# A change to a kernel

A Trainium2 kernel in raw Bass. Each change is traced through the code before it is run; then its result is given, and at the end why.

## The inputs

From the reference program:

~~~python
D_MODEL = 1024
BATCH = 1
SEQ = 256
DEPTH = 2
GRID_W = 64
CTX_LEN = 256
N_MIXERS = 2
N_A_LAYERS = (DEPTH + 1) // 2
N_B_LAYERS = DEPTH // 2
D_FF = 2816
N_MOD = 9
EPS = 1e-6
ROPE_BASE = 10000.0
Q_BLOCK = 128
NEG_INF = -1e30
A_HEADS = 8
A_HEAD_DIM = 64
A_V_DIM = 2 * A_HEAD_DIM
A_QKV_COLS = 3 * A_HEADS * A_V_DIM
A_WIDTH = A_HEADS * A_V_DIM
B_Q_HEADS = 16
B_KV_HEADS = 4
B_HEAD_DIM = 64
B_GROUP = B_Q_HEADS // B_KV_HEADS
B_QKV_COLS = (B_Q_HEADS + 2 * B_KV_HEADS) * B_HEAD_DIM
B_WIDTH = B_Q_HEADS * B_HEAD_DIM
WINDOW = 128
BAND_BLOCK = 128
DEPTH_2 = 1
N_HEADS_DIL = 6
N_HEADS_MOBA = 6
N_HEADS_MEM = 4
N_HEADS_MIX = N_HEADS_DIL + N_HEADS_MOBA + N_HEADS_MEM
HEAD_DIM = D_MODEL // N_HEADS_MIX
W_DIL = N_HEADS_DIL * HEAD_DIM
W_MOBA = N_HEADS_MOBA * HEAD_DIM
W_MEM = N_HEADS_MEM * HEAD_DIM
MIX_WIDTH = W_DIL + W_MOBA + W_MEM
IN_WIDTH = 3 * W_DIL + 3 * W_MOBA + W_MEM
DIL_CONFIGS = ((128, 1), (512, 4), (2048, 16))
MOBA_BLOCK = 256
MOBA_TOPK = 3
def setup_inputs(seed=0):
    out = dict(first_inputs(seed))
    for name, value in second_inputs(seed + 1).items():
        if name != "x":
            out[name + "_2"] = value
    return out
def setup_inputs(seed=0):
    import zlib
    import numpy as np
    out = dict(_drawn_inputs(seed))
    spreads = {}
    factors = {'a_q_gain': 2.822,
     'a_k_gain': 2.705,
     'b_q_gain': 7.103,
     'b_k_gain': 7.031,
     'b_sink': 8.0,
     'qg_dil_2': 5.651,
     'kg_dil_2': 5.344,
     'qg_moba_2': 5.583,
     'kg_moba_2': 5.316,
     'qg_mem_2': 4.609,
     'kg_mem_2': 4.853,
     'g_memtok_2': 3.481,
     'og_dil_2': 15.614,
     'og_moba_2': 15.169,
     'og_mem_2': 20.372,
     'g_ffn_2': 11.875}
    for name, (base, spread) in spreads.items():
        noise = np.random.default_rng([zlib.crc32(name.encode()), seed]).standard_normal(out[name].shape)
        drawn = base * np.exp(spread * noise) if base else spread * noise
        out[name] = jnp.asarray(drawn.astype(out[name].dtype))
    for name, factor in factors.items():
        out[name] = (out[name] * factor).astype(out[name].dtype)
    return out
~~~

## The kernel

This version passes the check below. Parts that the changes do not touch are left out, as marked.

~~~python
from contextlib import ExitStack
import concourse.bass as bass
from concourse import mybir
F32 = mybir.dt.float32
F32R = mybir.dt.float32r
F16 = mybir.dt.float16
U32 = mybir.dt.uint32
ACT = mybir.ActivationFunctionType
ALU = mybir.AluOpType
AX_X = mybir.AxisListType.X
P = 128
D = 1024
KC = D // P
NT = 256
HALVES = 2
FC = 22
WO_T = 3
R = 4
AHEAD = 3
# ... lines 20 to 27 left out
STRIP = 32
# ... lines 29 to 33 left out
BATCH_MAX = 10
SIDE_ADDS = 4 * ADA_TILES
C_AT = 2 * (BATCH_MAX - 1)
# ... lines 37 to 44 left out
EARLY_CHUNKS = ROUTE_CHUNKS + SPREAD_GROUPS
# ... lines 46 to 57 left out
def stream_plan():
    at, first = 0, {}
# ... lines 60 to 65 left out
        first[name] = at
# ... lines 67 to 78 left out
def ring_plan():
    at, first = 0, {}
# ... lines 81 to 86 left out
        first[name] = at
# ... lines 88 to 93 left out
def split_at(t):
    return t - max(0, min(t, ADA_TO) - ADA_FROM)
# ... lines 96 to 98 left out
def program(nc, w_stream, x_in, mem_in, small_in, const_in, rope_in, fan_in, mask_in, bias_in, sub_in, gelu_dram, out):
    with ExitStack() as ctx:
        def sb(name, shape, at, dt=F32):
            return nc.alloc_sbuf_tensor_at(name, shape, dt, offset=at)
        def sem(name):
            return ctx.enter_context(nc.semaphore(name))
# ... lines 105 to 107 left out
        w_hi = sb("w_hi", [P, R, D], base + 16 * KB, F32R)
        w_lo = sb("w_lo", [P, R, D], base + 32 * KB, F32R)
        X = sb("X", [P, HALVES, KC, NT], base + 48 * KB)
        H = sb("H", [P, HALVES, 2, KC, NT], base + 64 * KB, F32R)
# ... lines 112 to 115 left out
        act_hi = sb("act_hi", [P, FC, 2 * NT], arena, F32R)
        act_lo = sb("act_lo", [P, FC, 2 * NT], arena + 44 * KB, F32R)
# ... lines 118 to 144 left out
        stage_raw = sb("stage_raw", [P, 2, 512], scratch)
        stage_sq = sb("stage_sq", [P, 2, 512], scratch + 4 * KB)
        stage_rs = sb("stage_rs", [P, 2, 512], scratch + 8 * KB)
        stage_y = sb("stage_y", [P, 2, 512], scratch + 12 * KB)
# ... lines 149 to 186 left out
        bank = [ctx.enter_context(nc.psum_tensor(f"bank{n}", [P, 512], F32)) for n in range(8)]
        in_loaded = sem("in_loaded")
        x_loaded = sem("x_loaded")
        rows_ready = sem("rows_ready")
        turned = sem("turned")
        mod_stored = sem("mod_stored")
        cs_ready = sem("cs_ready")
        mod_ready = sem("mod_ready")
# ... lines 195 to 200 stand in the diff
        sq_ready = sem("sq_ready")
        x_squared = sem("x_squared")
        x_added = sem("x_added")
        x_summed = sem("x_summed")
        sq_used = sem("sq_used")
        x_sq_ready = sem("x_sq_ready")
# ... lines 207 to 223 left out
        silu_done = sem("silu_done")
# ... lines 225 to 244 left out
        def h_ap(kind, c, halves):
            return H[:, :, kind, c, :] if halves == "LC" else H[:, "LC".index(halves), kind, c, :]
# ... lines 247 to 261 left out
        for name, halves, groups, src, (scale, shift), summed in (
                ("pre0", "LC", whole, x_src("LC"), modulated(0, 0, 1), False),
                ("mix_a", "LC", whole, x_src("LC"), modulated(0, 3, 4), True),
                ("post0", "LC", whole, x_src("LC"), modulated(0, 6, 7), True),
                ("pre1", "LC", whole, x_src("LC"), modulated(1, 0, 1), True),
                ("mix_b", "LC", whole, x_src("LC"), modulated(1, 3, 4), True),
# ... lines 268 to 289 left out
        def piece_count(u, m, half=None):
# ... lines 291 to 308 left out
        def next_splits(stage, u, m):
            per = WO_T if stage[:2] == "wo" else 1
# ... lines 311 to 329 left out
        PROJ = {
# ... lines 331 to 371 left out
        STRIPS = {"wi0": bank[4], "pair_a": bank[5], "wi1": bank[4], "wi2": bank[4]}
# ... lines 373 to 385 left out
        def wi_steps(engine, f, step, unrolled=False):
            n, last = hosts(f), FC // 2
# ... lines 388 to 421 left out
        def _(sp):
            for to, src in ((small[:, :], small_in), (consts[:, :, :], const_in)):
                sp.dma_start(to, src).then_inc(in_loaded, 16)
# ... lines 425 to 429 left out
            def load_tile(stage, at, i=0):
# ... lines 431 to 434 left out
                if not isinstance(i, int):
                    if is_ada(t):
                        sp.wait_ge(tile_used, t + 1 - R + R * i)
                    else:
                        sp.wait_ge(lo_ready, split_at(t) + 1 - R + R * i)
                elif t >= R:
                    if is_ada(t - R):
                        sp.wait_ge(tile_used, t + 1 - R)
                    else:
                        sp.wait_ge(lo_ready, split_at(t - R) + 1)
# ... lines 445 to 499 left out
        def _(act):
            chain = [0]
            def link(ins):
                chain[0] += 1
                ins.then_inc(act_chain, 1)
                act.wait_ge(act_chain, chain[0])
            def split(t, i=0, per=0):
                if isinstance(i, int):
                    t, per = t + per * i, 0
# ... lines 509 to 511 left out
                act.wait_ge(raw_loaded[s], 16 * (t // R + 1) + 16 * (per // R) * i)
                if t >= R or per:
                    act.wait_ge(tile_used, t - R + 1 + per * i)
                nc.scalar.activation(w_hi[:, s, :], raw[:, s, :], ACT.Copy).then_inc(hi_ready, 1)
            def batch_out(host):
                if host[:2] == "wi":
                    act.wait_ge(part_summed, groups_before(int(host[2:]) + 1))
                else:
                    act.wait_ge(tile_used, ada_first(HOSTED[host][-1]) + ADA_TILES)
# ... lines 521 to 556 left out
            def norm(name, before={}):
# ... lines 558 to 577 left out
                if n["summed"]:
                    act.wait_ge(x_sums_ready, sums_before(n["update"]) + 1)
# ... lines 580 to 583 left out
                else:
                    at = 0
                    for g, (chunks, size) in enumerate(n["groups"]):
                        for c in chunks:
# ... lines 588 to 590 left out
                            nc.scalar.activation(cols(stage_sq[:, at % 2, :], hv), n["src"](c), ACT.Square,
# ... lines 592 to 604 left out
            def squares(update, m, halves):
                act.wait_ge(x_done, piece_count(update, m, halves[0]))
                if m >= 3:
                    act.wait_ge(acc_ready, acc_count(update, min(m - 2, added_rows(update)[-1])))
                src = X[:, :, m, :] if halves == "LC" else X[:, "LC".index(halves), m, :]
                to = squares_of(m)[:, half_cols(halves)]
                nc.scalar.activation(to.rearrange("p (a n) -> p a n", a=2) if halves == "LC" else to, src, ACT.Square,
                                     scale=D ** -0.5).then_inc(x_sq_ready, 1)
            def rows_out(update, m, tiles):
                halves, n = UPDATES[update]
# ... lines 615 to 617 left out
                squares(update, m, halves if m < KC - n else "L")
            def ffn(f, halves, update):
# ... lines 620 to 622 left out
                    act.wait_ge(mem_loaded, 16)
                    ins = nc.scalar.activation(mem_squares[:, :, :], mem[:, :, :], ACT.Square, scale=D ** -0.5)
                    ins.then_inc(mem_sq, 1)
                link(nc.scalar.activation(tiny[:, 8:9], tiny[:, 0:1], ACT.Silu))
                def chunks(i, side, done):
                    for jj in range(2):
                        t = t0 + 2 * jj
# ... lines 630 to 638 stand in the diff
                                             ).then_inc(act_hi_ready, 1)
                    if f == 0 and isinstance(i, int) and i == 0:
                        act.wait_ge(mem_sums, 1)
                        nc.scalar.activation(mem_rs[:, :], bank[6][:, 0:NT], ACT.Sqrt, bias=tiny[:, 0:1]
                                             ).then_inc(mem_root, 1)
                        link(nc.scalar.activation(tiny[:, 8:9], tiny[:, 0:1], ACT.Silu))
                wi_steps(act, f, chunks)
                root_table()
                for m in range(KC):
                    rows_out(update, m, next_splits(f"wo{f}", update, m))
            def project(stage, early=None):
# ... lines 650 to 660 left out
                for k, t in enumerate(tiles):
                    w = width(t["halves"])
                    if stage != "qkv_b" or k + AHEAD < len(tiles):
                        split(t0 + k + AHEAD)
                    if early and k == len(tiles) - 1:
                        early(0)
                    act.wait_ge(tile_used, t0 + k + 1)
# ... lines 668 to 673 left out
                    ins = nc.scalar.activation(stage_raw[:, k % 2, 0:w], proj_bank(k)[:, 0:w], ACT.Copy)
# ... lines 675 to 690 left out
            def attend_a():
                def exps(u):
                    p, q = units_a[u]
                    lo, hi = unit_keys("pair_a", q)
# ... lines 695 to 702 left out
                def copies(u):
                    p, q = units_a[u]
                    lo, hi = unit_keys("pair_a", q)
# ... lines 706 to 727 left out
                last = len(units_a)
# ... lines 729 to 750 left out
            def attention(pair):
                plan = PAIRS[pair]
                units, per = plan["units"], plan["per"]
                def exps(u):
                    p, q = units[u]
                    lo, hi = unit_keys(pair, q)
# ... lines 757 to 768 left out
                def copies(u):
                    p, q = units[u]
                    lo, hi = unit_keys(pair, q)
# ... lines 772 to 858 left out
            nc.scalar.activation(H[:, 1, 0, :, :], mem[:, :, :], ACT.Copy).then_inc(mem_split, 1)
# ... lines 860 to 882 left out
            def gelu_out(i, q, first=False, at=0):
                act.wait_ge(tile_used, t0 + at + q + 1 + R * i)
# ... lines 885 to 931 left out
            def hi_of(c, b):
                act.wait_ge(of("peer", "w_ready"), c + 1)
                nc.scalar.activation(pw_hi[:, b, :], pw[:, b, :], ACT.Copy).then_inc(of("peer", "w_hi"), 1)
# ... lines 935 to 938 left out
            def early_v(i, q, last):
                if not (last and q == R - 1):
                    act.wait_ge(tile_used, t1 + q + R * i)
# ... lines 942 to 953 left out
            for b in range(2):
                split(t2 + b + AHEAD)
                act.wait_ge(tile_used, t2 + b + 1)
                gelu_of(EARLY_CHUNKS + b, b)
                hi_of(EARLY_CHUNKS + b, b)
            def two_chunks(i):
                for b in range(2):
# ... lines 961 to 963 left out
                    act.wait_ge(tile_used, t + 1 + 4 * i)
                    gelu_of(c, b)
                    split(t + 1 + AHEAD, i, 4)
                    act.wait_ge(tile_used, t + 2 + 4 * i)
# ... lines 968 to 971 left out
            act.wait_ge(tile_used, N_RING)
# ... lines 973 to 976 left out
        def _(dve):
            chain = [0]
            def link(ins):
                chain[0] += 1
                ins.then_inc(dve_chain, 1)
                dve.wait_ge(dve_chain, chain[0])
            def split(t, i=0, per=0):
                if isinstance(i, int):
                    t, per = t + per * i, 0
# ... lines 986 to 988 left out
                dve.wait_ge(hi_ready, split_at(t) + 1 + per * i)
                nc.vector.tensor_tensor(w_lo[:, s, :], raw[:, s, :], w_hi[:, s, :].bitcast(F32), ALU.subtract
                                        ).then_inc(lo_ready, 1)
            def batch_store(host):
# ... lines 993 to 996 left out
                src = STRIPS[host][:, 0:8 * n].rearrange("p (j n v) -> p n j v", j=4, v=2)
                nc.vector.tensor_tensor(to, src, added[:, :, :, None].to_broadcast([P, n, 4, 2]), ALU.add
                                        ).then_inc(mod_stored, 1)
            def start_store(b):
                dve.wait_ge(turned, b + 1)
                to, added = modulation(0, len(ADA_ORDER))
                src = bank[6 + b][:, 0:16].rearrange("p (j n v) -> p n j v", j=4, v=2)
# ... lines 1004 to 1008 left out
            def norm(name, after={}):
# ... lines 1010 to 1012 left out
                def low(c):
# ... lines 1014 to 1027 left out
                            ins = nc.vector.scalar_tensor_tensor(out=cols(z_buf(c), hv), in0=n["src"](c),
                                                                 scalar=n["scale"](c, 0), in1=cols(rs, hv),
                                                                 op0=ALU.mult, op1=ALU.mult)
                        else:
                            ins = nc.vector.tensor_tensor(cols(z_buf(c), hv), n["src"](c), cols(rs, hv), ALU.mult)
# ... lines 1033 to 1039 left out
            def norm_by_halves(name, split_next, rest_of_update):
# ... lines 1041 to 1049 left out
                def low(step):
# ... lines 1051 to 1053 left out
                    nc.vector.tensor_tensor(H[:, half, 1, c, :], stage_y[:, c % 2, half_cols("LC"[half])],
                                            H[:, half, 0, c, :].bitcast(F32), ALU.subtract).then_inc(hl_ready, 1)
# ... lines 1056 to 1060 left out
                low(0)
                split(split_next[-1])
                z(2)
                low(1)
                rest_of_update()
                z(3)
                low(2)
                z(4)
                low(3)
                z(5)
                low(4)
                turn_rs(1)
                for step in range(6, 2 * KC):
                    z(step)
                    low(step - 1)
                low(2 * KC - 1)
            def update(m, half, src, gate):
                return nc.vector.scalar_tensor_tensor(out=X[:, half, m, :], in0=src, scalar=gate, in1=X[:, half, m, :],
                                                      op0=ALU.mult, op1=ALU.add)
            def add_squares(u, m):
                dve.wait_ge(x_sq_ready, piece_count(u, m))
                w = width(UPDATES[u][0])
                nc.vector.tensor_tensor(stage_sq[:, 0, 0:w], stage_sq[:, 0, 0:w], squares_of(m)[:, 0:w], ALU.add
                                        ).then_inc(acc_ready, 1)
            def late_rows(stage, u, half, gate, per):
                for m in range(KC - late(u), KC):
                    if half == "L":
                        dve.wait_ge(half_done, late_count(u, m))
                    else:
                        dve.wait_ge(tile_used, RING[stage] + per * (m + 1))
                    update(m, "LC".index(half), late_bank(u, m, half)[:, half_cols(half)],
                           gate(m, "LC".index(half))).then_inc(x_done, 1)
            def rows_out(stage, u, gate, per):
                halves, n = UPDATES[u]
                for m in range(KC):
                    for t in next_splits(stage, u, m)[0]:
                        split(t)
                    if m - 1 in added_rows(u):
# ... lines 1099 to 1106 stand in the diff
            def ffn(f, layer, which, halves, up):
                w = width(halves)
                t0, t1 = RING[f"wi{f}"], RING[f"wo{f}"]
                def side_tile(j, n):
                    before = groups_before(f)
                    dve.wait_ge(side_loaded[n % 2], 16 * (2 * before + n // 2 + 1) + 32 * j)
                    for k in range(2):
                        for v in range(2):
                            add = 4 * n + 2 * k + v
                            src, scale = ada_side[:, n % 2, k * 512:(k + 1) * 512], cs[:, 2 * n + k, C_AT + v:C_AT + v + 1]
                            if add >= 2:
                                dve.wait_ge(side_added, SIDE_ADDS * before + add - 1 + SIDE_ADDS * j)
                                ins = nc.vector.scalar_tensor_tensor(out=part[:, v, :], in0=src, scalar=scale,
                                                                     in1=part[:, v, :], op0=ALU.mult, op1=ALU.add)
                            else:
                                if not (isinstance(j, int) and before + j == 0):
                                    dve.wait_ge(part_summed, before + j)
                                ins = nc.vector.tensor_scalar(part[:, v, :], src, scale, None, ALU.mult)
                            ins.then_inc(side_added, 1)
                def chunks(i, side, done):
                    for jj in range(2):
# ... lines 1128 to 1144 stand in the diff
                            side_tile(side, 2 * jj + 1)
                    if f == 0 and isinstance(i, int) and i == 0:
                        dve.wait_ge(mem_root, 1)
                        link(nc.vector.reciprocal(mem_rs[:, :], mem_rs[:, :]))
                        for c in range(KC):
                            ins = nc.vector.scalar_tensor_tensor(out=mem[:, c, :], in0=mem[:, c, :],
                                                                 scalar=sm("g_mem", c), in1=mem_rs[:, :],
# ... lines 1152 to 1169 left out
            def project(stage, early=None):
# ... lines 1171 to 1178 left out
                def scaled(k):
# ... lines 1180 to 1185 left out
                    to = stage_y[:, y % 2, 0:w] if t["rope"] else dest(t)
                    nc.vector.scalar_tensor_tensor(out=to, in0=stage_raw[:, k % 2, 0:w], scalar=sm(t["gain"]), in1=rs,
                                                   op0=ALU.mult, op1=ALU.mult).then_inc(of(stage, "y_ready"), 1)
                def second(k):
# ... lines 1190 to 1196 left out
                    src = bank[4 + z % 2][:, 0:w]
# ... lines 1198 to 1259 left out
            def attend_a():
                def maxima(u):
                    p, q = units_a[u]
                    lo, hi = unit_keys("pair_a", q)
# ... lines 1264 to 1271 left out
                def weigh(u):
                    p, q = units_a[u]
                    lo, hi = unit_keys("pair_a", q)
# ... lines 1275 to 1283 left out
                def o_squares(p):
                    dve.wait_ge(of("pair_a", "o_sq"), p + 1)
                    nc.vector.tensor_reduce(o_sums[:, p, :], stage_sq[:, p % 2, :].rearrange("p (q e) -> p q e", q=4),
                                            AX_X, ALU.add).then_inc(of("pair_a", "o_summed"), 1)
# ... lines 1288 to 1301 left out
                def low(c):
# ... lines 1303 to 1309 left out
                last = len(units_a)
# ... lines 1311 to 1342 left out
            def attention(pair):
                plan = PAIRS[pair]
                units, per = plan["units"], plan["per"]
                def maxima(u):
                    p, q = units[u]
                    lo, hi = unit_keys(pair, q)
# ... lines 1349 to 1356 left out
                    for c in range(2):
                        src = bank[2 * b + c][:, 0:n]
                        head = 2 * p + c
                        if pair == "pair_b":
                            add, least = mask[:, q, :], sm("sink", head)
                        else:
                            add = bias[:, head, q, :] if head < 12 else zeros[:, 0:NT]
# ... lines 1364 to 1371 left out
                def weigh(u):
                    p, q = units[u]
                    lo, hi = unit_keys(pair, q)
# ... lines 1375 to 1385 left out
                def low(p):
# ... lines 1387 to 1417 left out
            nc.vector.tensor_reduce(strip_sum[:, :], ident.rearrange("p (n w) -> p w n", w=STRIP)[:, 0:C_AT + 2, :], AX_X,
                                    ALU.add).then_inc(cs_ready, 1)
# ... lines 1420 to 1427 left out
            def first_norm():
# ... lines 1429 to 1440 left out
                def low(c):
# ... lines 1442 to 1526 left out
            def route_low(n):
                t = RING["peer"] + AHEAD + n
                if n == 0 or n - 1 not in own_lows:
                    dve.wait_ge(lo_ready, split_at(t))
# ... lines 1531 to 1595 left out
            dve.wait_ge(lo_ready, split_at(RING["peer"] + ROUTE_CHUNKS + AHEAD))
            def onehots(i, q, first):
# ... lines 1598 to 1601 left out
                for n in range(TOKENS_PER_GROUP):
                    nc.vector.tensor_scalar(spread2[:, q % 2, n, :], iota16[:, :], idx_T[:, 1, bass.ds(tok + n, 1)], None,
                                            ALU.is_equal)
                    for part in range(2):
                        gate = idx_T[:, 2, bass.ds(tok + n, 1)] if part == 0 else gate_lo[:, bass.ds(tok + n, 1)]
# ... lines 1607 to 1617 left out
            def weight(c, b, src):
                nc.vector.tensor_tensor(pw[:, b, :], src, G[:, c, :], ALU.mult).then_inc(of("peer", "w_ready"), 1)
            def weight_low(c, b):
                dve.wait_ge(of("peer", "w_hi"), c + 1)
                nc.vector.tensor_tensor(pw_lo[:, b, :], pw[:, b, :], pw_hi[:, b, :].bitcast(F32), ALU.subtract
                                        ).then_inc(of("peer", "w_lo"), 1)
# ... lines 1624 to 1656 left out
            dve.wait_ge(tile_used, N_RING)
# ... lines 1658 to 1660 left out
            for c in range(KC):
                dve.wait_ge(of("peer", "out_turned"), c - c % 2 + 2)
                nc.vector.tensor_tensor(X[:, 0, c, :], X[:, 0, c, :],
                                        bank[4 + c // 2][:, (c % 2) * NT:(c % 2 + 1) * NT], ALU.add).then_inc(of("peer", "out_ready"), 1)
        @block.gpsimd
        def _(pool):
            def norm_by_halves(name):
                n = NORMS[name]
                for step in range(2 * KC):
                    half, c = step // KC, step % KC
                    cut = half_cols("LC"[half])
# ... lines 1672 to 1674 left out
                    nc.gpsimd.tensor_scalar(stage_y[:, c % 2, cut], z_buf(c)[:, cut], n["scale"](c, half),
                                            n["shift"](c, half), ALU.mult, ALU.add).then_inc(y_ready, 1)
            def norm(name):
                n = NORMS[name]
                for c in range(KC):
# ... lines 1680 to 1682 left out
                    for b in range(len(n["halves"])):
                        half = "LC".index(n["halves"][b])
                        cut = slice(b * NT, (b + 1) * NT)
                        ins = nc.gpsimd.tensor_scalar(stage_y[:, c % 2, cut], z_buf(c)[:, cut], n["scale"](c, half),
                                                      n["shift"](c, half), ALU.mult, ALU.add)
                    ins.then_inc(y_ready, 1)
            def project(stage):
                for t in PROJ[stage]:
# ... lines 1691 to 1696 left out
                    nc.gpsimd.tensor_tensor(stage_z[:, 1, 0:w], stage_y[:, y % 2, 0:w], rope[:, 0, 0:w], ALU.mult
                                            ).then_inc(of(stage, "cos_ready"), 1)
            def low_parts(steps):
                for n in steps:
                    t = RING["peer"] + AHEAD + n
                    if n == steps[0]:
                        pool.wait_ge(lo_ready, split_at(t))
                    pool.wait_ge(hi_ready, split_at(t) + 1)
                    nc.gpsimd.tensor_tensor(w_lo[:, t % R, :], raw[:, t % R, :], w_hi[:, t % R, :].bitcast(F32),
                                            ALU.subtract).then_inc(lo_ready, 1)
            for name in ("mix_a", "qkv_a", "post0", "pre1", "mix_b", "qkv_b", "post1"):
# ... lines 1708 to 1720 left out
            for steps in POOL_LOWS:
                low_parts(steps)
        @block.tensor
        def _(pe):
            def passes(to, s, block_at, hi, lo, first, last):
                cut = slice(block_at * P, (block_at + 1) * P)
# ... lines 1727 to 1732 stand in the diff
                    ins = passes(to[:, 0:width(halves)], t % R, k, h_ap(0, k, halves), h_ap(1, k, halves),
                                 k == 0, k == KC - 1)
                ins.then_inc(tile_used, 1)
            def strips(to, n, tile, row, first):
                for k in range(2):
                    at = STRIP * ((2 * n + k) % 4)
                    ins = nc.tensor.matmul(to[at:at + STRIP, :], cs[:, 2 * n + k, C_AT - 2 * row:C_AT - 2 * row + STRIP],
                                           tile[:, k * 512:(k + 1) * 512], start=first and n < 2, stop=n >= 2, skip_group_check=True)
# ... lines 1741 to 1756 left out
            def side_sum(f, j):
                to, first = STRIPS[f"wi{f}"], 2 * BATCH_MAX - 1
                pe.wait_ge(side_added, SIDE_ADDS * (groups_before(f) + j + 1))
                for v in range(2):
                    for half in range(2):
                        at, cut = STRIP * (2 * v + half), slice(half * NT, (half + 1) * NT)
                        ins = nc.tensor.matmul(to[at:at + STRIP, cut], row_pick[:, first - 2 * j - v:first - 2 * j - v + STRIP],
                                               part[:, v, cut], start=j == 0, stop=j == hosts(f) - 1, skip_group_check=True)
# ... lines 1765 to 1768 left out
            def ada_product(pair, g, tiles):
# ... lines 1770 to 1773 left out
                for n in tiles:
                    strips(STRIPS[pair], n, raw[:, (ada_first(g) + n) % R, :], row, row == 0).then_inc(tile_used, 1)
# ... lines 1776 to 1786 left out
            def x_sums(update, half):
                direct = range(KC - max(1, late(update)), KC)
                cut = half_cols(half)
                pe.wait_ge(acc_ready, acc_count(update, added_rows(update)[-1]))
                nc.tensor.matmul(sums_bank(half)[:, cut], ones, stage_sq[:, 0, cut], start=True, stop=False,
                                 skip_group_check=True)
                for m in direct:
                    pe.wait_ge(x_sq_ready, piece_count(update, m, half[0]))
                    ins = nc.tensor.matmul(sums_bank(half)[:, cut], ones, squares_of(m)[:, cut], start=False,
                                           stop=m == KC - 1, skip_group_check=True)
                ins.then_inc(x_sums_ready, 1)
            def first_by_halves(name, targets, t0):
                n = NORMS[name]
                for step in range(2 * KC):
                    half, k = step // KC, step % KC
                    pe.wait_ge(hl_ready, n["chunk_at"] + step + 1)
                    for at, to in enumerate(targets):
                        if step == 0:
                            pe.wait_ge(lo_ready, split_at(t0 + at) + 1)
                        ins = passes(to[:, half_cols("LC"[half])], (t0 + at) % R, k, h_ap(0, k, "LC"[half]),
                                     h_ap(1, k, "LC"[half]), k == 0, k == KC - 1)
                        if step == 2 * KC - 1:
                            ins.then_inc(tile_used, 1)
                    if step == 1:
                        x_sums(n["update"], "C")
            def first_products(name, targets, t0, halves):
                if NORMS[name]["by_halves"]:
                    first_by_halves(name, targets, t0)
                    return
                pe.wait_ge(lo_ready, split_at(t0) + len(targets))
                if name in ("post1", "ffn_c"):
                    keep_warm(bank[3], 3)
                w = width(halves)
# ... lines 1820 to 1827 stand in the diff
                t0 = RING["wi0"]
                for k in chunks:
                    pe.wait_ge(hl_ready, k + 1)
                    for n in range(AHEAD):
                        if k == 0:
                            pe.wait_ge(lo_ready, split_at(t0 + n) + 1)
                        ins = passes(bank[n][:, :], (t0 + n) % R, k, h_ap(0, k, "LC"), h_ap(1, k, "LC"), k == 0, k == KC - 1)
                        if k == KC - 1:
                            ins.then_inc(tile_used, 1)
            def ffn(f, name, halves, update):
                w = width(halves)
                t0, t1 = RING[f"wi{f}"], RING[f"wo{f}"]
                def steps(i, side, done):
                    if isinstance(i, int) and i == 0:
                        if f:
                            first_products(name, bank[0:AHEAD], t0, halves)
                        else:
                            first_chunks(range(2, KC))
                        if f == 0:
                            pe.wait_ge(mem_sq, 1)
                            for c in range(KC):
# ... lines 1849 to 1858 stand in the diff
                            batch_turn(f"wi{f}")
                wi_steps(pe, f, steps, True)
                if f == 0:
                    pe.wait_ge(mem_root, 1)
                if hosts(f):
                    pe.wait_ge(mod_stored, BATCH[f"wi{f}"] + 1)
                def row(m, half, sums_at=None):
                    cut = half_cols(half)
                    whole_row = m < KC - late(update)
                    to = bank[4 + m % 4] if whole_row else late_bank(update, m, half)
                    for kk in range(WO_T):
                        t = t1 + WO_T * m + kk
                        pe.wait_ge(lo_ready, split_at(t) + 1)
# ... lines 1872 to 1878 stand in the diff
                            ins.then_inc(tile_used, 1)
                    if not whole_row and half == "L":
                        ins.then_inc(half_done, 1)
                rows(update, row)
            def rows(update, row):
                halves, n = UPDATES[update]
                for m in range(KC - n):
                    if m >= 4:
                        pe.wait_ge(x_done, piece_count(update, m - 4))
                    row(m, halves)
                for half in "LC" if n else ():
                    for m in range(KC - n, KC):
                        pe.wait_ge(x_done, piece_count(update, m - 4 if half == "L" else 4 + m - (KC - n)))
                        row(m, half, 3 if half == "C" and m == KC - n else None)
                if not n:
                    x_sums(update, halves)
            def project(stage, name=None, early=None):
                tiles = PROJ[stage]
                t0 = RING[stage]
                if name:
                    first_products(name, [proj_bank(k) for k in range(AHEAD)], t0, tiles[0]["halves"])
                def tile_product(k):
# ... lines 1901 to 1906 left out
                    product(proj_bank(k), t0 + k, tiles[k]["halves"])
# ... lines 1908 to 1916 left out
                def rotation(k):
# ... lines 1918 to 1925 left out
                    if t["kind"] == "v":
                        for b in range(w // P):
                            ins = nc.tensor.transpose(to[:, b * P:(b + 1) * P], stage_raw[:, k % 2, b * P:(b + 1) * P],
# ... lines 1929 to 1968 left out
            def attend_a():
                last = PROJ["qkv_a"][-1]
                pe.wait_ge(of("qkv_a", "y_ready"), last["y"])
                pe.wait_ge(of("qkv_a", "z_ready"), last["z"])
                def scores(u):
                    p, q = units_a[u]
                    lo, hi = unit_keys("pair_a", q)
# ... lines 1976 to 1982 left out
                def transposes(u):
                    p, q = units_a[u]
                    lo, hi = unit_keys("pair_a", q)
# ... lines 1986 to 1992 left out
                def values(p):
# ... lines 1994 to 1997 left out
                    for q in range(4):
                        cut = slice(q * P, (q + 1) * P)
                        first = unit_keys("pair_a", q)[0] // P
# ... lines 2001 to 2004 left out
                last = len(units_a)
# ... lines 2006 to 2020 left out
            def turn_heads(heads):
                for c in heads:
# ... lines 2023 to 2025 left out
                    for q in range(4):
                        cut = slice(q * P, (q + 1) * P)
                        ins = nc.tensor.transpose(head_bank(c)[:, cut], Q[:, c, cut], ident)
                    ins.then_inc(of("pair_a", "o_turned"), 1)
            def first_heads(targets, t0):
                turn_heads(range(4))
                for k in range(KC):
                    pe.wait_ge(of("pair_a", "ol_ready"), k + 1)
                    for n, to in enumerate(targets):
                        if k == 0:
                            pe.wait_ge(lo_ready, split_at(t0 + n) + 1)
                        ins = passes(to[:, :], (t0 + n) % R, k, h_ap(0, k, "LC"), h_ap(1, k, "LC"), k == 0, k == KC - 1)
                        if k == KC - 1:
                            ins.then_inc(tile_used, 1)
                    if k + 4 < KC:
                        turn_heads(range(k + 4, k + 5))
            def attention(pair):
                plan = PAIRS[pair]
                units, per, stage = plan["units"], plan["per"], plan["proj"]
                tiles = PROJ[stage]
                q_of = Qc if pair == "pair_c" else Q
                def scores(u):
                    p, q = units[u]
                    lo, hi = unit_keys(pair, q)
# ... lines 2050 to 2067 left out
                def transposes(u):
                    p, q = units[u]
                    lo, hi = unit_keys(pair, q)
# ... lines 2071 to 2080 left out
                def values(u):
# ... lines 2082 to 2088 left out
                    cut = slice(q * P, (q + 1) * P)
# ... lines 2090 to 2099 left out
                def first(u):
# ... lines 2101 to 2116 left out
            def project_out(stage, halves, update, name=None):
# ... lines 2118 to 2122 left out
                def row(m, half, sums_at=None):
# ... lines 2124 to 2129 left out
                    pe.wait_ge(lo_ready, split_at(t0 + m) + 1)
# ... lines 2131 to 2135 left out
                    ins.then_inc(half_done if half == "L" else tile_used, 1)
# ... lines 2137 to 2155 left out
            first, steps = attention("pair_b")
# ... lines 2157 to 2162 left out
            first, steps = attention("pair_c")
# ... lines 2164 to 2182 left out
            for n in range(3):
                for t in range(2):
                    src = sel[:, n, t, :] if n < 2 else gate_tok[:, t, :]
# ... lines 2186 to 2215 left out
            def down(t, c, b, i=0, per=0, first=False):
                pe.wait_ge(lo_ready, split_at(t) + 1 + per * i)
                pe.wait_ge(of("peer", "w_lo"), c + 1)
# ... lines 2219 to 2225 left out
                ins.then_inc(tile_used, 1)
# ... lines 2227 to 2241 left out
            for c in range(KC):
                dh, cut = c // 4, slice(c * P, (c + 1) * P)
# ... lines 2244 to 2248 left out
def kernel(**inputs):
# ... lines 2250 to 2268 left out
    first = EARLY_CHUNKS
# ... lines 2270 to 2343 left out
~~~

## The check

Each version is built for the chip and then run in the instruction-level simulator with its race detector on. The run must end, and the outputs must be finite and agree with the reference within bounds. A version can fail by a data race, a semaphore race, a deadlock, NaN or inf, wrong values, a read of memory that it has not written, or a refusal by the build. The simulator fills memory that was never written with NaN and refuses most reads of bytes that still belong to an earlier tile. The race detector takes semaphore waits and drains, with what follows from them, as order. Queue order serves between TensorE's matmuls and transposes, except in the row-tile case below; on another engine it does not order a compute instruction's write after an earlier compute instruction's read, whatever the distance. It also counts as data races, when nothing orders them, two engines on one PSUM bank and 32-partition quadrant, reads included; two matmuls from different row tiles of one tiling mode into one bank and quadrant; and two Pool instructions in which different Q7 cores both read or both write the same 16 partitions, the cores being counted from each operand's start partition. A wait on an engine's compute instruction covers its earlier compute instructions. Most reads of SBUF or PSUM bytes last written under another tensor's name are refused, padding included.

## Change 1, to the kernel above

~~~diff
--- before.py
+++ after.py
@@ -195,6 +195,8 @@
         mem_split = sem("mem_split")
         raw_loaded = [sem(f"raw_loaded{s}") for s in range(R)]
         hi_ready = sem("hi_ready")
+        gate_added = sem("gate_added")
+        linear_added = sem("linear_added")
         lo_ready = sem("lo_ready")
         tile_used = sem("tile_used")
         x_done = sem("x_done")
@@ -630,9 +632,13 @@
                         if done and jj == 1:
                             batch_out(f"wi{f}")
                         split(t + AHEAD, i, 4)
-                        act.wait_ge(tile_used, t + 1 + 4 * i)
-                        nc.scalar.activation(stage_raw[:, jj, 0:w], bank[2 * jj][:, 0:w], ACT.Silu
-                                             ).then_inc(silu_done, 1)
+                        if f == 3:
+                            act.wait_ge(gate_added, 2 * i + jj + 1)
+                            src = stage_y[:, jj, NT:2 * NT]
+                        else:
+                            act.wait_ge(tile_used, t + 1 + 4 * i)
+                            src = bank[2 * jj][:, 0:w]
+                        nc.scalar.activation(stage_raw[:, jj, 0:w], src, ACT.Silu).then_inc(silu_done, 1)
                         split(t + 1 + AHEAD, i, 4)
                         act.wait_ge(a_ready, FC * f + 2 * i + jj + 1)
                         nc.scalar.activation(act_hi[:, 2 * i + jj, 0:w], stage_y[:, jj, 0:w], ACT.Copy
@@ -1099,8 +1105,12 @@
                         add_squares(u, m - 1)
                     if m < KC - n:
                         dve.wait_ge(tile_used, RING[stage] + per * (m + 1))
-                        for half in range(len(halves)):
-                            ins = update(m, half, bank[4 + m % 4][:, half * NT:(half + 1) * NT], gate(m, half))
+                        if stage == "wo3":
+                            link(update(m, 0, bank[4 + m % 4][:, 0:NT], gate(m, 0)))
+                            ins = update(m, 0, bank[4 + m % 4][:, NT:2 * NT], gate(m, 0))
+                        else:
+                            for half in range(len(halves)):
+                                ins = update(m, half, bank[4 + m % 4][:, half * NT:(half + 1) * NT], gate(m, half))
                         ins.then_inc(x_done, 1)
                 if n:
                     late_rows(stage, u, "L", gate, per)
@@ -1128,17 +1138,33 @@
                         t = t0 + 2 * jj
                         j = FC * f + 2 * i + jj
                         split(t + AHEAD, i, 4)
+                        if f == 3:
+                            dve.wait_ge(tile_used, t + 1 + 4 * i)
+                            nc.vector.tensor_reduce(stage_y[:, jj, NT:2 * NT],
+                                                    bank[2 * jj][:, :].rearrange("p (a n) -> p n a", a=2), AX_X, ALU.add
+                                                    ).then_inc(gate_added, 1)
                         split(t + 1 + AHEAD, i, 4)
                         if done and jj == 1:
                             batch_store(f"wi{f}")
-                        dve.wait_ge(silu_done, j + 1)
-                        dve.wait_ge(tile_used, t + 2 + 4 * i)
-                        nc.vector.tensor_tensor(stage_y[:, jj, 0:w], stage_raw[:, jj, 0:w], bank[2 * jj + 1][:, 0:w],
+                        if f == 3:
+                            dve.wait_ge(tile_used, t + 2 + 4 * i)
+                            nc.vector.tensor_reduce(stage_raw[:, jj, NT:2 * NT],
+                                                    bank[2 * jj + 1][:, :].rearrange("p (a n) -> p n a", a=2), AX_X,
+                                                    ALU.add).then_inc(linear_added, 1)
+                            dve.wait_ge(linear_added, 2 * i + jj + 1)
+                            dve.wait_ge(silu_done, j + 1)
+                            linear = stage_raw[:, jj, NT:2 * NT]
+                        else:
+                            dve.wait_ge(silu_done, j + 1)
+                            dve.wait_ge(tile_used, t + 2 + 4 * i)
+                            linear = bank[2 * jj + 1][:, 0:w]
+                        nc.vector.tensor_tensor(stage_y[:, jj, 0:w], stage_raw[:, jj, 0:w], linear,
                                                 ALU.mult).then_inc(a_ready, 1)
                         if side is not None:
                             side_tile(side, 2 * jj)
                         dve.wait_ge(act_hi_ready, j + 1)
-                        nc.vector.tensor_tensor(act_lo[:, 2 * i + jj, 0:w], stage_y[:, jj, 0:w],
+                        low = act_hi[:, 2 * i + jj, NT:2 * NT] if f == 3 else act_lo[:, 2 * i + jj, 0:w]
+                        nc.vector.tensor_tensor(low, stage_y[:, jj, 0:w],
                                                 act_hi[:, 2 * i + jj, 0:w].bitcast(F32), ALU.subtract
                                                 ).then_inc(act_lo_ready, 1)
                         if side is not None:
@@ -1727,6 +1753,15 @@
                 nc.tensor.matmul(to, w_hi[:, s, cut], hi, start=first, stop=False, skip_group_check=True)
                 nc.tensor.matmul(to, w_hi[:, s, cut], lo, start=False, stop=False, skip_group_check=True)
                 return nc.tensor.matmul(to, w_lo[:, s, cut], hi, start=False, stop=last, skip_group_check=True)
+            def wide_passes(to, s, block_at, both, hi, first, last):
+                cut = slice(block_at * P, (block_at + 1) * P)
+                nc.tensor.matmul(to[:, :], w_hi[:, s, cut], both, start=first, stop=False, skip_group_check=True)
+                return nc.tensor.matmul(to[:, 0:NT], w_lo[:, s, cut], hi, start=False, stop=last, skip_group_check=True)
+            def wide_product(to, t, i=0, per=0):
+                pe.wait_ge(lo_ready, split_at(t) + 1 + per * i)
+                for k in range(KC):
+                    ins = wide_passes(to, t % R, k, H[:, 0, :, k, :], h_ap(0, k, "L"), k == 0, k == KC - 1)
+                ins.then_inc(tile_used, 1)
             def product(to, t, halves, i=0, per=0):
                 pe.wait_ge(lo_ready, split_at(t) + 1 + per * i)
                 for k in range(KC):
@@ -1820,8 +1855,11 @@
                 for k in range(KC):
                     pe.wait_ge(hl_ready, NORMS[name]["chunk_at"] + k + 1)
                     for n, to in enumerate(targets):
-                        ins = passes(to[:, 0:w], (t0 + n) % R, k, h_ap(0, k, halves), h_ap(1, k, halves), k == 0,
-                                     k == KC - 1)
+                        if name == "post1":
+                            ins = wide_passes(to, (t0 + n) % R, k, H[:, 0, :, k, :], h_ap(0, k, "L"), k == 0, k == KC - 1)
+                        else:
+                            ins = passes(to[:, 0:w], (t0 + n) % R, k, h_ap(0, k, halves), h_ap(1, k, halves), k == 0,
+                                         k == KC - 1)
                         if k == KC - 1:
                             ins.then_inc(tile_used, 1)
             def first_chunks(chunks):
@@ -1849,10 +1887,16 @@
                                 ins = nc.tensor.matmul(bank[6][:, 0:NT], ones, mem_squares[:, c, :], start=c == 0,
                                                        stop=c == KC - 1)
                             ins.then_inc(mem_sums, 1)
-                        product(bank[AHEAD], t0 + AHEAD, halves)
+                        if f == 3:
+                            wide_product(bank[AHEAD], t0 + AHEAD)
+                        else:
+                            product(bank[AHEAD], t0 + AHEAD, halves)
                         return
                     for q in range(4):
-                        product(bank[q], t0 + q, halves, i, 4)
+                        if f == 3:
+                            wide_product(bank[q], t0 + q, i, 4)
+                        else:
+                            product(bank[q], t0 + q, halves, i, 4)
                         if q == 1 and hosts(f) and isinstance(i, int) and i <= hosts(f):
                             side_sum(f, i - 1)
                         if q == 2 and done:
@@ -1872,7 +1916,10 @@
                         pe.wait_ge(act_lo_ready, FC * f + min(FC, KC * (kk + 1)))
                         for k in range(min(KC, FC - KC * kk)):
                             j = KC * kk + k
-                            ins = passes(to[:, cut], t % R, k, act_hi[:, j, cut], act_lo[:, j, cut], j == 0, j == FC - 1)
+                            if f == 3:
+                                ins = wide_passes(to, t % R, k, act_hi[:, j, :], act_hi[:, j, 0:NT], j == 0, j == FC - 1)
+                            else:
+                                ins = passes(to[:, cut], t % R, k, act_hi[:, j, cut], act_lo[:, j, cut], j == 0, j == FC - 1)
                             if j == sums_at:
                                 x_sums(update, "L")
                         if whole_row or half == "C":
~~~

### Trace

1. The hunks, in order.
 - Two semaphores are added, `gate_added` and `linear_added`.
 - ACT `chunks`: for `f == 3`, Silu waits on `gate_added` and reads `stage_y[:, jj, NT:2*NT]` instead of `bank[2*jj]`.
 - DVE `rows_out`: for `wo3`, two chained updates of `X[:, 0, m, :]` read the two halves of `bank[4 + m % 4]`.
 - DVE `chunks`: for `f == 3`, a reduce of each gate bank goes to `stage_y[:, jj, NT:]` and one of each linear bank goes to `stage_raw[:, jj, NT:]`. The low part goes to `act_hi[:, 2 * i + jj, NT:]`.
 - PE: `wide_passes` and `wide_product` are added.
 - PE: `first_products` for `post1`, the `f == 3` steps and the `wo` rows use them.

2. Arithmetic of `wide_passes`. `H` is `[P, HALVES, 2, KC, NT]`, so `H[:, 0, :, k, :]` is `[P, 2, 256]`: hi then lo of half L, with dim 0 stepping partitions. The first matmul writes 512 columns: w_hi·hi in 0:256 and w_hi·lo in 256:512. The second adds w_lo·hi to 0:256. The sum of the two halves is exactly the three old products. One output is 512 fp32 = 2 KiB, which is one bank.

3. Written-bits. At k=0 `start=True` covers all 512 columns, clears the bank and overwrites. The narrow matmul has `start=False` and adds. At k=1..7 both add. Could a missing `stop` on columns 256:512 matter? The Trainium skill's PSUM page says last_mm behaves like flag 0 with no observable effect, and `skip_group_check=True` is given. The suspicion closes.

4. Legality of the reduces. The input `bank[2 * jj][:, :].rearrange("p (a n) -> p n a", a=2)` is `[P, 256, 2]` fp32 in PSUM, one PSUM input. The output is `[P, 256]` fp32 in SBUF. The final multiply reads two SBUF operands from partition 0. The argument order matches the existing `o_sums` reduce. No narrow dtype is accumulated.

5. Gate handoff, trip 0, jj=0. DVE waits `tile_used` for tile t0, reduces bank 0 and sets `gate_added` to 1. ACT waits for 2*0+0+1=1. At jj=1 the wait is 2. A middle trip i=5 gives 11 and 12; the last, i=10, gives 21 and 22, equal to FC=22. Only `f == 3` increments it. `linear_added` counts the same way.

6. Could the order of splits deadlock? ACT does split(t+3), waits gate, Silu, split(t+4). DVE does split(t+3), reduce, then split(t+4), which waits on the hi after Silu. The reduce precedes that wait and depends only on tile t, whose lo came earlier. Then DVE waits tile t+1, whose split is also earlier. ACT next waits `a_ready`, which DVE gives after `silu_done`. There is no cycle.

7. Bank reuse. Does PE overwrite bank 0 while the DVE reduce reads it? The next tile in bank 0 is t0+4, and PE needs its `lo_ready`, issued by DVE at split(t+1+AHEAD), after the reduce. Bank 1 is reused by tile t0+5, whose split is at jj=1 `split(t + AHEAD)`, after the linear reduce. Bank 2 goes with tile 6, split at jj=1 after the second gate reduce. Bank 3 goes with tile 7, split at the next trip's jj=0. Each lo increment follows the reader on DVE, and a wait on it covers earlier DVE instructions. Closed for banks 0 to 3.

8. `stage_y[:, jj, NT:]` rewritten at trip i. Its reader is ACT Silu of trip i-1, and DVE waited that `silu_done`. `stage_raw[:, jj, NT:]` is read by the DVE multiply of trip i-1. Queue order does not order this write after that read. The multiply increments `a_ready`, ACT waits for it before `act_hi_ready`, and DVE waits for `act_hi_ready`. That orders it.

9. The read after write on one engine: the multiply reads `stage_raw[:, jj, NT:]` after `dve.wait_ge(linear_added, 2*i+jj+1)`. The old multiply write over `stage_y[:, jj, 0:w]`, after the DVE subtraction read of trip i-1, is still covered through lo_ready, PE and the wait on tile t+2.

10. ACT drops its direct `tile_used` wait. Its write of `stage_raw[:, jj, 0:w]` on the first trip needs older readers finished. `gate_added` follows DVE's `tile_used` wait, so the same order arrives transitively. ACT's `split` has its own `tile_used` wait for w_hi.

11. Low part in `act_hi[:, 2 * i + jj, NT:]`. ACT writes 0:w with w=256 and DVE writes 256:512, so they are disjoint. PE waits `act_lo_ready` for FC*3 + min(22, 8*(kk+1)), i.e. 74, 82, 88, before reading `act_hi[:, j, :]`. Both halves are then written under the name `act_hi`. Whether another buffer in the arena is live in those gaps during ffn 3 rests on left-out lines; the printed rows interleave at 1 KiB inside `act_hi`, so an alias there is not shown.

12. Halves. The new code assumes `f == 3` is "L" and its norm is `post1`. The norm tuple and the call are left out. The restriction of `keep_warm` to `post1` and `ffn_c`, and the absence of `wi3` in `STRIPS`, fit that. `mem_split` writes `H[:, 1, ...]`, which `H[:, 0, ...]` does not touch. `hl_ready` marks the low part complete, so kind 1 is written before the read.

13. `wo3` rows. The wide pass fills `bank[4 + m % 4]`, and a row with m≥4 waits `x_done` of m-4. DVE's increment sits on the second update, which follows the first through `link`, so both bank reads are covered. `link` waits `dve_chain` before the second update reads X, so the value is not stale. The loop over m is static, so the Python counter holds. With an L-only update and n=0, `late_rows` is not entered. `x_sums` comes after the rows, unchanged.

14. Forecast. No failing access is found. The riskiest new access is the DVE rewrite of `stage_raw[:, jj, NT:2*NT]` over its own earlier read; the `dve.wait_ge(act_hi_ready, j + 1)` line closes it. What remains uncertain is the hidden halves of `post1` and the arena aliases. The version should pass.

Verdict before the run: it passes the check (chance of passing: 84 in 100).

### Result

The version passed the check. It also gave the right result on a Trainium2 chip.

## Why change 1 passed

A near version deadlocked:

~~~text
DeadlockException: Deadlock detected!
simulate(): machine quiescent with 40 timeline(s) still parked — deadlock:
  core 0 I-17160: parked on SemWait { wait: SyncWait { sync_type: semaphore, id: 114, ant_name: Some("lo_ready"), wait_mode: sem_ge_imm, wait_value: Some(268), wait_reg: None }, receive_overhead_ns: 29 }
  core 0 I-204
~~~

From that version to this one:

~~~diff
--- before.py
+++ after.py
@@ -197,4 +197,5 @@
         hi_ready = sem("hi_ready")
         gate_added = sem("gate_added")
+        linear_added = sem("linear_added")
         lo_ready = sem("lo_ready")
         tile_used = sem("tile_used")
@@ -1148,7 +1149,8 @@
                         if f == 3:
                             dve.wait_ge(tile_used, t + 2 + 4 * i)
-                            link(nc.vector.tensor_reduce(stage_raw[:, jj, NT:2 * NT],
-                                                         bank[2 * jj + 1][:, :].rearrange("p (a n) -> p n a", a=2), AX_X,
-                                                         ALU.add))
+                            nc.vector.tensor_reduce(stage_raw[:, jj, NT:2 * NT],
+                                                    bank[2 * jj + 1][:, :].rearrange("p (a n) -> p n a", a=2), AX_X,
+                                                    ALU.add).then_inc(linear_added, 1)
+                            dve.wait_ge(linear_added, 2 * i + jj + 1)
                             dve.wait_ge(silu_done, j + 1)
                             linear = stage_raw[:, jj, NT:2 * NT]
@@ -1757,5 +1759,5 @@
                 return nc.tensor.matmul(to[:, 0:NT], w_lo[:, s, cut], hi, start=False, stop=last, skip_group_check=True)
             def wide_product(to, t, i=0, per=0):
-                pe.wait_ge(lo_ready, t + 1 + per * i)
+                pe.wait_ge(lo_ready, split_at(t) + 1 + per * i)
                 for k in range(KC):
                     ins = wide_passes(to, t % R, k, H[:, 0, :, k, :], h_ap(0, k, "L"), k == 0, k == KC - 1)
~~~

Two things differ. The near version ordered the linear reduce with `link`, whose Python counter does not follow a loop index as `2 * i + jj + 1` does. In trips that run from one traced body its waits would pass too early, which is a risk to ordering and not what parks `lo_ready`. The deadlock comes from the count that `wide_product` waits for. `lo_ready` counts split tiles, not ring tiles: `split_at(t)` takes off `max(0, min(t, ADA_TO) - ADA_FROM)`, because the ada tiles of that range have no low part. `tile_used` counts ring tiles. The passing line is `pe.wait_ge(lo_ready, split_at(t) + 1 + per * i)`, as in `product`.

The near version had `pe.wait_ge(lo_ready, t + 1 + per * i)`. Past `ADA_FROM` this asks for more low parts than tile t needs. Splits run only `AHEAD` = 3 tiles in front, and a further one needs a slot freed by `act.wait_ge(tile_used, t - R + 1 + per * i)`. That increment comes from the parked TensorE product. The message shows `lo_ready` parked at `sem_ge_imm` 268. An immediate 268 fits t = 267 and likely the first `wide_product(bank[AHEAD], t0 + AHEAD)`; the engine and `RING["wi3"]` are not printed. The rule comes from the code; the message gives the semaphore and value.

With the right count, the wait also guards the banks: the `lo_ready` increment for the next tile in bank 0, 1, 2 or 3 stands after the reduce that empties that bank. `start=True` over all 512 columns then clears the bank's written bits, as the Trainium skill's PSUM page states.

The trace in hindsight. The forecast was right, but the trace never tested the count that broke the near version. Step 7 leans on it ("PE needs its `lo_ready`") without evaluating `split_at(t) + 1` against `t + 1`; its split positions and bank order recount correctly. Steps 3, 5, 8 and 13 close real risks: the written bits, the gate counts 1 to 22, the rewrite of `stage_raw`, and the link between the two updates of X.

Step 9 is false in "the wait on tile t+2": `dve.wait_ge(tile_used, t + 2 + 4 * i)` is a count met by tile t + 1 of that trip. The order it claims still holds.

Steps 11 and 12 rested on left-out lines for arena aliases, the halves of `post1` and `hl_ready`, and step 13 guessed n = 0. The simulator pass settles these for that run; the right chip result is separate evidence.

To carry over. When a new helper waits on a counter that some ring tiles skip, check that its wait value uses the counter's own index (`split_at(t)` for `lo_ready`) and not the ring index that `tile_used` follows.
